# A change to a kernel

A Trainium2 kernel in raw Bass. Each change is traced through the code before it is run; then its result is given, and at the end why.

## The inputs

From the reference program:

~~~python
D_MODEL = 1024
BATCH = 1
SEQ = 512
DEPTH = 2
N_MIXERS = 2
RWKV_HEAD_SIZE = 64
RWKV_HEADS = D_MODEL // RWKV_HEAD_SIZE
DECAY_LORA = 64
AAA_LORA = 64
GATE_LORA = 160
GN_EPS = 64e-5
N_SHIFT_BRANCHES = 6
POOL_WINDOWS = (2, 4, 8, 16)
POOL_GROUPS = 4
POOL_GROUP_WIDTH = D_MODEL // POOL_GROUPS
PEER_HEADS = 8
N_KEYS = 128
N_EXPERTS = N_KEYS * N_KEYS
PEER_TOPK = 16
PEER_DK = 256
PEER_DK_HALF = PEER_DK // 2
PEER_BLOCK = 128
ALPHA = (2 * DEPTH) ** 0.25
BETA = (8 * DEPTH) ** -0.25
LN_EPS = 1e-5
N_MOD = 6
kernel_name = 'hybrid_rwkv7_pool_peer_deepnorm_adaln'
_drawn_inputs = setup_inputs
def setup_inputs(seed: int = 0) -> dict:
    key = jax.random.key(seed)
    ks = list(jax.random.split(key, 32))
    D = D_MODEL
    n_rwkv = (DEPTH + 1) // 2
    n_pool = DEPTH // 2
    H, N = RWKV_HEADS, RWKV_HEAD_SIZE
    return {
        'x': _normal(ks[0], (BATCH, SEQ, D), 1.0),
        'c': _normal(ks[1], (BATCH, D), 1.0),
        'ada_w': _normal(ks[2], (DEPTH, D, N_MOD * D), D ** -0.5),
        'ada_b': _normal(ks[3], (DEPTH, N_MOD * D), 0.02),
        'ln_g': 1.0 + _normal(ks[4], (DEPTH, 2, D), 0.05),
        'ln_b': _normal(ks[5], (DEPTH, 2, D), 0.02),
        'rw_mu': jax.random.uniform(ks[6], (n_rwkv, N_SHIFT_BRANCHES, D), jnp.float32),
        'rw_w_rkv': _normal(ks[7], (n_rwkv, 3, D, D), D ** -0.5),
        'rw_w0': jax.random.uniform(ks[8], (n_rwkv, D), jnp.float32, -6.0, -1.0),
        'rw_w1': _normal(ks[9], (n_rwkv, D, DECAY_LORA), 0.5 * D ** -0.5),
        'rw_w2': _normal(ks[10], (n_rwkv, DECAY_LORA, D), 0.5 * DECAY_LORA ** -0.5),
        'rw_a0': _normal(ks[11], (n_rwkv, D), 0.1),
        'rw_a1': _normal(ks[12], (n_rwkv, D, AAA_LORA), D ** -0.5),
        'rw_a2': _normal(ks[13], (n_rwkv, AAA_LORA, D), AAA_LORA ** -0.5),
        'rw_g1': _normal(ks[14], (n_rwkv, D, GATE_LORA), D ** -0.5),
        'rw_g2': _normal(ks[15], (n_rwkv, GATE_LORA, D), GATE_LORA ** -0.5),
        'rw_k_k': 0.85 + _normal(ks[16], (n_rwkv, D), 0.05),
        'rw_k_a': 1.0 + _normal(ks[17], (n_rwkv, D), 0.05),
        'rw_r_k': _normal(ks[18], (n_rwkv, H, N), 0.1),
        'rw_lnx_g': 1.0 + _normal(ks[19], (n_rwkv, D), 0.05),
        'rw_lnx_b': _normal(ks[20], (n_rwkv, D), 0.02),
        'rw_w_o': _normal(ks[21], (n_rwkv, D, D), BETA * D ** -0.5),
        'pl_w_in': _normal(ks[22], (n_pool, D, D), D ** -0.5),
        'pl_w_grp': _normal(ks[23], (n_pool, POOL_GROUPS, POOL_GROUP_WIDTH, POOL_GROUP_WIDTH), POOL_GROUP_WIDTH ** -0.5),
        'pl_scale': 1.0 + _normal(ks[24], (n_pool, D), 0.1),
        'pl_w_out': _normal(ks[25], (n_pool, D, D), BETA * D ** -0.5),
        'pe_w_q': _normal(ks[26], (DEPTH, D, PEER_HEADS * PEER_DK), D ** -0.5),
        'pe_keys': _normal(ks[27], (DEPTH, PEER_HEADS, 2, N_KEYS, PEER_DK_HALF), PEER_DK_HALF ** -0.5),
        'pe_u': _normal(ks[28], (DEPTH, N_EXPERTS, D), D ** -0.5),
        'pe_v': _normal(ks[29], (DEPTH, N_EXPERTS, D), BETA),
    }
def setup_inputs(seed=0):
    import zlib
    import numpy as np
    out = dict(_drawn_inputs(seed))
    spreads = {}
    factors = {'rw_w1': 2.95, 'rw_w2': 3.056, 'rw_a0': 3.197, 'rw_lnx_g': 3.126, 'rw_lnx_b': 4.54}
    for name, (base, spread) in spreads.items():
        noise = np.random.default_rng([zlib.crc32(name.encode()), seed]).standard_normal(out[name].shape)
        drawn = base * np.exp(spread * noise) if base else spread * noise
        out[name] = __import__('jax').numpy.asarray(drawn.astype(out[name].dtype))
    for name, factor in factors.items():
        out[name] = (out[name] * factor).astype(out[name].dtype)
    return out
~~~

## The kernel

This version passes the check below. Parts that the changes do not touch are left out, as marked.

~~~python
from contextlib import ExitStack
import concourse.bass as bass
from concourse import mybir
F32 = mybir.dt.float32
F32R = mybir.dt.float32r
U32 = mybir.dt.uint32
ALU = mybir.AluOpType
ACT = mybir.ActivationFunctionType
AX = mybir.AxisListType
P = 128
HEAD = 64
TOPK = 16
POOL_WINDOWS = (2, 4, 8, 16)
DEPTH = 2
# ... lines 15 to 17 left out
N_MOD = 6
LOG_DECAY = -float(2.718281828459045 ** -0.5)
LOWEST = -3.0e38
class Chain:
    def __init__(self, eng, sem, per=0):
        self.eng, self.sem, self.per, self.base, self.n, self.turn = eng, sem, per, 0, 0, None
# ... lines 24 to 26 left out
    def send(self, ins):
        ins.then_inc(self.sem, 1)
        self.n += 1
# ... lines 30 to 34 left out
    def enter(self, turn, first=0):
# ... lines 36 to 39 left out
def hold(eng, spare):
    eng.sem_inc(spare, 1)
def signals(nc, ctx, prefix):
    made = []
    def sem(name):
        made.append(nc.alloc_semaphore(prefix + name))
        return made[-1]
    def end():
        nc.clear_and_free_semaphores(made)
# ... lines 49 to 54 left out
    def __call__(self, name, shape, dtype=F32):
# ... lines 56 to 64 left out
FIRST_MODS = 2
BESIDE_PRODUCTS = DEPTH * N_MOD - FIRST_MODS
AT_COND, AT_BIAS = 88, 96
COLS = AT_BIAS + DEPTH * N_MOD * 8
SCAN_LEVELS = 5
HALF_P = P // 2
def scan_views(held):
    at, views = 0, {}
# ... lines 73 to 77 left out
def turn_x(pe, const, x_sb, banks, x_loaded, x_turned, h_made):
    TT, KT = x_sb.shape[1], x_sb.shape[2] // P
    for k in range(KT):
        if k >= 2:
            pe.wait_ge(h_made, k - 1)
        for t in range(TT):
            if k == 0 and x_loaded is not None:
                pe.wait_ge(x_loaded[t], 16)
            mm = pe.transpose(banks[k % 2][:, t * P:(t + 1) * P], x_sb[:, t, k * P:(k + 1) * P], const["ident"][:])
        mm.then_inc(x_turned, 1)
def modulate(nc, dve, const, layer, which, banks, hT, at, x_turned, h_made):
    KT, S = hT.shape[1], 512
    for k in range(KT):
        dve.wait_ge(x_turned, k + 1)
        col = (layer * N_MOD + which) * KT + k
        shift, scale = const["modT"][:, col:col + 1], const["modT"][:, col + KT:col + KT + 1]
        nc.vector.tensor_scalar(hT[:, k, at:at + S], banks[k % 2][:, 0:S], scale, shift, ALU.mult,
                                ALU.add).then_inc(h_made, 1)
def phase_rwkv_products(nc, const, arena, rw, xT, p, cols_in, const_in, heads_in, scan_in, ada, mod_rows):
    with ExitStack() as ctx:
        sem = signals(nc, ctx, "rwp_")
        KT, S = xT.shape[1], xT.shape[2]
        D = KT * P
        TT = S // P
        HALF = D // 2
        DL, AL, GL = p["w1"].shape[1], p["a1"].shape[1], p["g1"].shape[1]
        GR = GL - P
        NH = D // HEAD
        modT, ones = const["modT"], const["ones"]
        cols = const["cols"]
# ... lines 108 to 189 stand in the diff
            sp.wait_ge(held_loaded, 16)
            sp.wait_ge(rows_stored, 16)
# ... lines 192 to 198 stand in the diff
                pool.dma_start(mod_w[:, n % NM], ada[FIRST_MODS + n // KT, n % KT]).then_inc(mod_loaded[n % NM], 16)
        @block.vector
        def _(dve):
            v = nc.vector
            ch = Chain(dve, sem("dve"))
            v.memset(tw[DL:DL + 1, :], 1.0).then_inc(row_made, 1)
            v.memset(hT[:, :, 0:1], 0.0).then_inc(pad_made, 1)
# ... lines 206 to 241 stand in the diff
                if k == 0:
                    if n >= 2 * KT:
                        dve.wait_ge(mod_summed, n // KT - 1)
                    v.tensor_scalar(acc, mod_w[:, n % NM], cond[:, 0:1], None, ALU.mult).then_inc(mod_used, 1)
                else:
# ... lines 247 to 274 stand in the diff
            for layer in range(DEPTH):
                for n in (1, 4):
                    m = layer * N_MOD + n
                    if m >= FIRST_MODS:
                        of_m = modT[:, m * KT:(m + 1) * KT]
                        ch(v.tensor_scalar(of_m, of_m, 1.0, None, ALU.add))
            dve.wait_ge(raw_turned, 1)
# ... lines 282 to 294 stand in the diff
                for k in range(KT):
# ... lines 296 to 364 stand in the diff
                take(R0 + m, rw["rT"][:, m], ACT.Copy)
            for m in range(KT):
# ... lines 367 to 394 stand in the diff
    with ExitStack() as ctx:
        sem = signals(nc, ctx, "scan_")
        KT, TT = D // P, S // P
        NH = D // HEAD
        RH = NH // 2
        RT = RH * HEAD // P
        STREAMS, SH = 2, RH // 2
        RD = RH * HEAD
        H = HALF_P
        ROUNDS = 2 * TT
        CENTRE = -LOG_DECAY * P / 2
        LV = SCAN_LEVELS
        cols, ident = const["cols"], const["ident"]
        c_kk, c_ka, c_rk = cols[:, 64:72], cols[:, 72:80], cols[:, 80:88]
        held = scan_views(rw["held"])
        masks, pairs = held["masks"], held["pairs"]
        levels = held["levels"].rearrange("p (n q) -> p n q", q=H)
        n16, to_heads = rw["n16"], held["spread"][0:NH].rearrange("h (m q) -> h m q", q=P)
        half_of = [slice(0, H), slice(H, P)]
        other = [slice(H, P), slice(0, H)]
        AR = arena("AR", [P, KT, 2, P])
        BT, KS = arena("BT", [P, KT, P]), arena("KS", [P, KT, P])
# ... lines 417 to 452 left out
        yc_made, sq_made, var_made, dev_made = sem("yc"), sem("sq"), sem("var"), sem("dev")
        rstd_made, y_finished = sem("rstd"), sem("y_finished")
        wo_loaded = [sem(f"wo{k}_loaded") for k in range(KT)]
# ... lines 456 to 464 left out
        def finish_y(eng, ch, K):
# ... lines 466 to 472 left out
            eng.tensor_tensor(rw["g"][:, c, rd], rw["g"][:, c, rd], yc[:], ALU.mult).then_inc(y_finished, 1)
        @block.sync
        def _(sp):
# ... lines 476 to 480 left out
            for k in range(KT):
                sp.dma_start(w_o["raw"][:, k], w_out[k * P:(k + 1) * P, :]).then_inc(wo_loaded[k], 16)
        @block.gpsimd
        def _(pool):
            g = nc.gpsimd
            ch = Chain(pool, sem("pool"))
            def prepare_keys(K):
# ... lines 488 to 492 left out
                    ins = g.tensor_scalar(t0[:, m], rw["kT"][:, n, c * P:(c + 1) * P], c_kk[:, n:n + 1], None, ALU.mult)
# ... lines 494 to 498 left out
                    ins = g.tensor_scalar(factor[:, m], rw["aT"][:, n, c * P:(c + 1) * P], c_ka[:, n:n + 1], omka[:, n:n + 1],
                                          ALU.mult, ALU.add)
                ins.then_inc(factor_made, 1)
                pool.wait_ge(factor_made, 2 * K + 1)
                g.tensor_tensor(factor[:], factor[:], chunk("kT", K), ALU.mult).then_inc(factor_made, 1)
# ... lines 504 to 520 left out
            for k in range(SPLIT_EARLY):
                pool.wait_ge(wo_rounded, k + 1)
                g.tensor_tensor(w_o["lo"][:, k], w_o["raw"][:, k], w_o["hi"][:, k].bitcast(F32), ALU.subtract).then_inc(wo_split, 1)
        @block.vector
        def _(dve):
# ... lines 526 to 542 left out
                ch(v.tensor_tensor(t1[:], t0[:], chunk("aT", K), ALU.mult))
# ... lines 544 to 558 left out
            def take_pairs(K, s):
                mine = slice(SH * s, SH * s + SH)
                dve.wait_ge(m4_made, RH * K + SH * (s + 1))
                for h in range(2):
                    part = half_of[h]
                    ins = v.tensor_tensor(pm[part, mine], m4[part, K % 2, mine, part],
# ... lines 565 to 577 left out
            def take_variance(K):
                dve.wait_ge(sq_made, K + 1)
                ch(v.tensor_reduce(st2[:], heads(ysq[:]), AX.X, ALU.add))
                v.tensor_scalar(st2[:], st2[:], 1.0 / HEAD, GN_EPS, ALU.mult, ALU.add).then_inc(var_made, 1)
            def invert_deviation(K):
                dve.wait_ge(dev_made, K + 1)
                v.reciprocal(st2[:], st2[:]).then_inc(rstd_made, 1)
            def add_state(K):
# ... lines 586 to 588 left out
                for h in range(2):
                    part = half_of[h]
# ... lines 591 to 630 left out
        def _(act):
# ... lines 632 to 705 left out
        def _(pe):
# ... lines 707 to 721 left out
            def sum_bonus(K):
# ... lines 723 to 726 left out
                for m in range(RT):
                    for h in range(2):
                        part = half_of[h]
                        mm = pe.matmul(bonB[part, 2 * m:2 * m + 2], rkp[:, m, part], rk_sum[:, RT * r + m], start=True, stop=True,
                                       skip_group_check=True)
# ... lines 732 to 740 left out
            def begin(K, s):
                pe.wait_ge(m4_made, RH * K + SH * (s + 1))
                for b in range(2):
                    pe.matmul(XY[s][:, b, 0:SH * H], identR[:], eyeR[:].rearrange("p i q -> p (i q)"), start=True, stop=False,
                              skip_group_check=True)
                pe.wait_ge(pm_made, STREAMS * K + (s + 1))
                for i in range(SH):
                    j = SH * s + i
                    for h in range(2):
                        part = half_of[h]
                        pe.matmul(tB[s][part, 0, i], pm[part, j], ident[part, part], start=False, stop=True, skip_group_check=True)
                    for h in range(2):
                        part = half_of[h]
                        mm = pe.matmul(tB[s][other[h], 1, i], ident[part, part], pm[part, j], start=False, stop=True,
                                       skip_group_check=True)
                mm.then_inc(d_done, 1)
            def level(K, n):
                before = STREAMS * LV * K + STREAMS * n
                for s in range(STREAMS):
                    pe.wait_ge(d_taken, before + (s + 1))
                    for i in range(SH):
                        j = SH * s + i
                        for h in range(2):
                            part = half_of[h]
                            mm = pe.matmul(zb[s][other[h], i], m4[part, K % 2, j, part], tt[part, 0, j], start=True, stop=True,
                                           skip_group_check=True)
                    mm.then_inc(z_done, 1)
                for s in range(STREAMS):
                    pe.wait_ge(zs_made, before + (s + 1))
                    for i in range(SH):
                        j = SH * s + i
                        for h in range(2):
                            pe.matmul(tB[s][half_of[h], 0, i], tt[other[h], 1, j], zs[other[h], j], start=False, stop=True,
                                      skip_group_check=True)
# ... lines 775 to 912 left out
def load_norm_rows(sp, kept, layer, which, mod_rows, ln_g, ln_b, loaded):
    D = ln_g.shape[0]
# ... lines 915 to 923 left out
    v, D = nc.vector, nt["square"].shape[1]
# ... lines 925 to 928 left out
    ch(v.scalar_tensor_tensor(out=t, in0=x, scalar=ALPHA, in1=t, op0=ALU.mult, op1=ALU.add, accum_out=total))
    v.tensor_scalar(nt["mean"][:, i:i + 1], total, -1.0 / D, None, ALU.mult).then_inc(nt["mean_made"], 1)
def norm_dev(nc, act, nt, i, t):
    a, D = nc.scalar, nt["square"].shape[1]
# ... lines 933 to 943 left out
    ch(v.scalar_tensor_tensor(out=t, in0=t, scalar=mean, in1=g_row[:], op0=ALU.add, op1=ALU.mult))
    v.scalar_tensor_tensor(out=x, in0=t, scalar=dev, in1=b_row[:], op0=ALU.mult, op1=ALU.add).then_inc(nt["normed"], 1)
SPLIT_EARLY = 5
def phase_mixer_out(nc, const, arena, kept, y_rows, w, x, load_norm):
    with ExitStack() as ctx:
        sem = signals(nc, ctx, "out0_")
        xt, gate, g_row, b_row = kept["x"], kept["gate"], kept["g_row"], kept["b_row"]
        TT, D = xt.shape[1], xt.shape[2]
        KT, S = D // P, TT * P
        nt = norm_tiles(arena, sem, D, TT)
        yhi, ylo = arena("yhi", [P, KT, S], F32R), arena("ylo", [P, KT, S], F32R)
        ps = ctx.enter_context(nc.psum_tensor("out0_ps", [P, 6, 512], F32))
        tb, yb = [ps[:, b] for b in (4, 5)], [ps[:, 0:2], ps[:, 2:4]]
        of_tile = [b.rearrange("p a q -> p (a q)") for b in yb]
        rows_loaded, x_loaded = sem("rows_loaded"), sem("x_loaded")
# ... lines 959 to 1021 left out
def phase_pool_mixer(nc, const, arena, base, kept, w_in, load_norm, p):
    with ExitStack() as ctx:
        sem = signals(nc, ctx, "pool_")
        xt, gate, g_row, b_row = kept["x"], kept["gate"], kept["g_row"], kept["b_row"]
        TT, D = xt.shape[1], xt.shape[2]
        KT, S = D // P, TT * P
# ... lines 1028 to 1031 left out
        arena = Arena(nc, "pool", w_in["end"], arena.end)
# ... lines 1033 to 1037 left out
        hT, lo = arena("hT", [P, KT, S]), Arena(nc, "poolhlo", h_at, arena.end)("lo", [P, KT, S], F32R)
# ... lines 1039 to 1044 left out
        ps = ctx.enter_context(nc.psum_tensor("pool_ps", [P, 8, 512], F32))
        ring, xb, cb = [ps[:, b] for b in range(KT)], [ps[:, 4], ps[:, 5]], ps[:, 6]
# ... lines 1047 to 1049 left out
        w_loaded = [sem(f"w{k}_loaded") for k in range(KT)]
        scale_turned, scale_made, counted = sem("scale_turned"), sem("scale"), sem("counted")
        x_turned, h_made, hi_made, lo_made = sem("x_turned"), sem("h_made"), sem("hi"), sem("lo")
        product_done, z_made, p_made = sem("product"), sem("z_made"), sem("p_made")
# ... lines 1054 to 1161 left out
            def make_h(k):
                dve.wait_ge(x_turned, k + 1)
                col = N_MOD * KT + k
                shift, by = const["modT"][:, col:col + 1], const["modT"][:, col + KT:col + KT + 1]
                v.tensor_scalar(hT[:, k], xb[k % 2], by, shift, ALU.mult, ALU.add).then_inc(h_made, 1)
# ... lines 1167 to 1219 left out
NU, NH, NL = 6, 3, 4
# ... lines 1221 to 1229 left out
def phase_peer(nc, const, arena, kept, pe_t, name, layer, w_q, keysT, uT, u_rows, v_tab, v_rows, mod_rows, w_dram, gelu_dram,
               load_norm, dst, w_next=None):
    with ExitStack() as ctx:
        sem = signals(nc, ctx, name + "_")
        x_sb = kept["x"]
        TT, D = x_sb.shape[1], x_sb.shape[2]
        KT, S = D // P, TT * P
# ... lines 1237 to 1242 left out
        GROUPS = P // G
# ... lines 1244 to 1248 left out
        HALF, HALF_TILES, PIECES = GROUPS // 2, BLOCK_TILES // 2, 4
# ... lines 1250 to 1286 left out
        hT, wq = early("hT", [P, KT, S]), early("wq", [P, 2, KT, 2 * P])
# ... lines 1288 to 1291 left out
        sc, rest = early("sc", [P, 2, TT, P]), kept["g_row"][:].rearrange("p (s t k) -> p s t k", t=TT, k=P)
# ... lines 1293 to 1312 left out
        acc = ctx.enter_context(nc.psum_tensor(f"{name}_acc", [P, TT, D], F32))
# ... lines 1314 to 1320 left out
        w_loaded = [sem("w0_loaded"), sem("w1_loaded")]
# ... lines 1322 to 1342 left out
        with nc.Block() as block:
# ... lines 1344 to 1515 left out
            def _(act):
# ... lines 1517 to 1551 left out
                def take_v(q, turns, e):
                    act.wait_ge(v_loaded[q % NU], 16 * (TURN // NU) * turns + 16 * (q // NU) + 16)
                    if q >= NH:
                        act.wait_ge(out_done, e - (NH - 1))
                    a.activation(vhi[:, q % NH], vr[:, q % NU], ACT.Copy).then_inc(vhi_made, 1)
# ... lines 1557 to 1612 left out
            def _(pool):
# ... lines 1614 to 1638 left out
                for k in range(KT):
                    pool.wait_ge(hhi_made, k + 1)
                    g.tensor_tensor(hlo[:, k], hT[:, k], hhi[:, k].bitcast(F32), ALU.subtract).then_inc(hlo_made, 1)
# ... lines 1642 to 1657 left out
                for e in range(ET):
                    q = e % NU
                    pool.wait_ge(vhi_made, e + 1)
                    g.tensor_tensor(vlo[:, q], vr[:, q], vhi[:, e % NH].bitcast(F32), ALU.subtract).then_inc(vlo_made, 1)
# ... lines 1662 to 1670 left out
            def _(dve):
# ... lines 1672 to 1681 left out
                def add_row(s):
# ... lines 1683 to 1687 left out
                    v.scalar_tensor_tensor(out=acc_g, in0=row[:, s % NG], scalar=p_g[:, s:s + 1], in1=acc_g, op0=ALU.mult,
                                           op1=ALU.add).then_inc(acc_made, 1)
# ... lines 1690 to 1706 left out
                for n in range(HEADS):
# ... lines 1708 to 1715 left out
                    first = val[:, 0].unsqueeze(3).to_broadcast([P, TT, TOPK, TOPK])
# ... lines 1717 to 1735 left out
                    v.tensor_scalar(idx[:, col], idx_f[:], float(layer * ET * P), None, ALU.add).then_inc(idx_made, 1)
                v.sem_inc(all_less, 1)
# ... lines 1738 to 1765 left out
                def weigh(e):
                    dve.wait_ge(gl_loaded[e % NU], 16 * (e // NU + 1))
                    dve.wait_ge(wt_loaded[e % NU // 2], 16 * (e // NU + 1))
                    if e >= NH:
                        dve.wait_ge(plo_made, e - NH + 1)
                    parts = lambda x: x.rearrange("p (b t) -> p b t", t=P // 2)
                    v.tensor_tensor(parts(pf[e % NH]), parts(gl[:, e % NU]), wt[:, e % NU // 2, :, e % 2], ALU.mult).then_inc(pf_made, 1)
                def low_p(e):
                    dve.wait_ge(phi_made, e + 1)
                    v.tensor_tensor(plo[:, e % NH], pf[e % NH], phi[:, e % NH].bitcast(F32), ALU.subtract).then_inc(plo_made, 1)
# ... lines 1776 to 1803 left out
def hybrid_trunk(nc, x, xT, ada, ln_g, ln_b, cols_in, const_in, heads_in, scan_in, rw_w_rkv, rw_w0, rw_w1, rw_w2, rw_a1, rw_a2,
# ... lines 1805 to 1807 left out
    S, D = x.shape
    KT, TT = D // P, S // P
# ... lines 1810 to 1815 left out
    made = fixed("made", [P, 3 * P])
    const = dict(made=made, ident=made[:, 0:P], ones=made[:, P:2 * P], iota=made[:, 2 * P:3 * P],
                 cols=fixed("cols", [P, COLS]), cond=fixed("cond", [P, KT]),
# ... lines 1819 to 1823 left out
    rw = {n: rwa(n, [P, KT, S]) for n in ("rT", "kT", "aT")}
    rw.update({n: rwa(n, [P, TT, D]) for n in ("s", "v", "g")})
    rw.update(n16=rwa("n16", [D // HEAD, S]), held=rwa("held", [P, 2304]))
    pr = dict(w0=rw_w0[0], w_rkv=rw_w_rkv[0], w1=rw_w1[0], w2=rw_w2[0], a1=rw_a1[0],
              a2=rw_a2[0], g1=rw_g1[0], g2=rw_g2[0], lnx_g=rw_lnx_g[0], lnx_b=rw_lnx_b[0])
# ... lines 1829 to 1840 left out
    def peer(layer, dst, w_next=None):
# ... lines 1842 to 1848 left out
_INS = ["x", "xT", "ada", "ln_g", "ln_b", "cols", "const", "heads", "scan", "rw_w_rkv", "rw_w0", "rw_w1", "rw_w2", "rw_a1", "rw_a2",
        "rw_g1", "rw_g2", "rw_lnx_g", "rw_lnx_b", "rw_w_o", "pl_w_in", "pl_w_grp", "pl_scale", "pl_w_out",
        "pe_wqP", "pe_keysT", "pe_uT", "pe_u", "pe_v"]
def constants(np):
    p, q = np.arange(P)[:, None], np.arange(P)[None, :]
    half, j = p % HALF_P, np.arange(HALF_P)[None, :]
    one = lambda x: np.broadcast_to(x, np.broadcast_shapes(x.shape, (P, 1))).astype(np.float32)
    heads = np.concatenate([one(np.arange(16)[None, :] == 2 * m + p // HEAD) for m in range(8)], 1)
    made = np.concatenate([one(p == q), np.ones((P, P), np.float32), np.broadcast_to(q, (P, P)).astype(np.float32)], 1)
    masks = np.concatenate([one(q > p), one(q >= p), one(q > p), one(q >= p)], 1)
    sums = np.concatenate([one(q >= p), one(q > p)], 1)
    levels = []
    for n in range(1, SCAN_LEVELS + 1):
        block = 1 << n
        levels.append(one((half // (2 * block) == j // (2 * block)) & (half % (2 * block) >= block) & (j % (2 * block) < block)))
    spread_ = np.concatenate([one((p < 16) & (p == 2 * m + q // HEAD)) for m in range(8)], 1)
    scan = np.concatenate([masks, sums, one(half == j), one((half % 2 == 0) & (j == half + 1))] + levels + [spread_], 1)
    return made, heads, scan
def laid_out(np, inputs):
    made = dict(inputs)
    of = lambda n: np.asarray(inputs[n])
    columns = lambda a: a.reshape(-1, P).T
# ... lines 1871 to 1876 stand in the diff
    L, D, _ = w_q.shape
    H = keys.shape[1]
    made["pe_wqP"] = w_q.reshape(L, D // P, P, H, 2 * P).transpose(0, 3, 2, 1, 4)
    made["pe_keysT"] = keys.reshape(L, 2 * H, P, P).transpose(0, 3, 1, 2)
    made["pe_u"], made["pe_v"] = u.reshape(-1, D), of("pe_v").reshape(-1, D)
    made["pe_uT"] = u.reshape(L, -1, P, D // P, P).transpose(0, 1, 4, 3, 2)
    return made
def kernel(**inputs):
    import numpy as np
    import concourse.bacc as bacc
    from concourse.bass_utils import run_bass_kernel_spmd
    nc = bacc.Bacc("TRN2", target_bir_lowering=False, num_devices=1)
    arrays, args = {}, []
    inputs = laid_out(np, inputs)
    for name in _INS:
        a = np.ascontiguousarray(inputs[name])
        arrays[f"in_{name}"] = a
        args.append(nc.dram_tensor(f"in_{name}", a.shape, mybir.dt.from_np(a.dtype), kind="ExternalInput").ap())
    args.append(nc.dram_tensor("out", arrays["in_x"].shape, F32, kind="ExternalOutput").ap())
    hybrid_trunk(nc, *args)
    r = run_bass_kernel_spmd(nc, [arrays], core_ids=[0])
    return r.results[0]["out"]
~~~

## The check

Each version is built for the chip and then run in the instruction-level simulator with its race detector on. The run must end, and the outputs must be finite and agree with the reference within bounds. A version can fail by a data race, a semaphore race, a deadlock, NaN or inf, wrong values, a read of memory that it has not written, or a refusal by the build. The simulator fills memory that was never written with NaN and refuses most reads of bytes that still belong to an earlier tile. The race detector takes semaphore waits and drains, with what follows from them, as order. Queue order serves between TensorE's matmuls and transposes, except in the row-tile case below; on another engine it does not order a compute instruction's write after an earlier compute instruction's read, whatever the distance. It also counts as data races, when nothing orders them, two engines on one PSUM bank and 32-partition quadrant, reads included; two matmuls from different row tiles of one tiling mode into one bank and quadrant; and two Pool instructions in which different Q7 cores both read or both write the same 16 partitions, the cores being counted from each operand's start partition. A wait on an engine's compute instruction covers its earlier compute instructions. Most reads of SBUF or PSUM bytes last written under another tensor's name are refused, padding included.

## Change 1, to the kernel above

~~~diff
--- before.py
+++ after.py
@@ -108,82 +108,97 @@
         cond, biasT, raw = const["cond"], cols[:, AT_BIAS:COLS], const["mod_raw"]
         hT = arena("hT", [P, KT, S + 1])
         xs = arena("xs", [P, 2, KT, S])
-        w = arena("w", [P, 2, KT, HALF])
+        OWN, MORE = KT, TT
+        w_own = arena("w", [P, OWN, D])
+        w = [w_own[:, n] for n in range(OWN)] + [rw["s"][:, n] for n in range(MORE)]
         tw, ta, tg = arena("tw", [DL + 1, S]), arena("ta", [AL, S]), arena("tg", [P, 2, S])
         sq, sig, mu1 = arena("sq", [P, 2, S]), arena("sig", [P, KT]), arena("mu1", [P, 48])
-        mod_acc, to_sum = arena("mod_acc", [P, D]), arena("to_sum", [P, KT, NH])
+        mod_acc, to_sum, bias1 = arena("mod_acc", [P, D]), arena("to_sum", [P, KT, NH]), arena("bias1", [P, 2 * KT])
         held = rw["held"]
         w1 = held[:, 0:KT * DL].rearrange("p (k e) -> p k e", e=DL)
         a1 = held[:, KT * DL:KT * (DL + AL)].rearrange("p (k e) -> p k e", e=AL)
         g1 = held[:, KT * (DL + AL):KT * (DL + AL + GL)].rearrange("p (k e) -> p k e", e=GL)
-        NF = 2 * KT * S // D
-        first_w = xs[:].rearrange("p a k s -> p (a k s)").rearrange("p (n d) -> p n d", d=D)
-        first_acc = w[:, 1].rearrange("p k s -> p (k s)").rearrange("p (n d) -> p n d", d=D)
+        NF = 4
+        first_w = [rw[n][:].rearrange("p k s -> p (k s)")[:, 2 * D * b:2 * D * b + 2 * D].rearrange("p (m k q) -> p m k q", m=2, q=P)
+                   for n in ("kT", "aT") for b in range(2)]
+        first_acc = [sq[:, b, 0:2 * P].rearrange("p (m q) -> p m q", q=P) for b in range(2)]
         mod_w = rw["g"]
         NM = mod_w.shape[1]
         mod_sum = [mod_acc[:], rw["aT"][:].rearrange("p k s -> p (k s)")[:, 0:D]]
         raw_rows = sq[0:modT.shape[1], 0, 0:P]
-        low = w[:, 0].rearrange("p k s -> p (k s)")
-        w2, a2, g2a, g2b = (low[0:DL + 1, 0:D], low[0:AL, D:2 * D], low[:, 2 * D:3 * D], low[0:GR, 3 * D:4 * D])
-        banks = [ctx.enter_context(nc.psum_tensor(f"rwp_ps{i}", [P, 512], F32)) for i in range(7)]
-        ring, mod_bank, norm_bank = banks[0:4], banks[4], banks[5]
-        first_sums = banks[6]
+        w2, a2, g2a, g2b = w[0][0:DL + 1, :], w[1][0:AL, :], w[2], w[3][0:GR, :]
+        RING = 6
+        ps = ctx.enter_context(nc.psum_tensor("rwp_ps", [P, 8, 512], F32))
+        ring, mod_bank, norm_bank = [ps[:, b] for b in range(RING)], ps[:, 6], ps[:, 7]
+        AT_FIRST = BESIDE_PRODUCTS * KT
+        first_sums = mod_bank[:, AT_FIRST:AT_FIRST + 2 * KT].rearrange("p (m k) -> p m k", k=KT)
         cols_loaded, const_loaded, held_loaded = sem("cols_loaded"), sem("const_loaded"), sem("held_loaded")
         x_loaded = [sem(f"x{k}_loaded") for k in range(KT)]
         sig_made, cond_made, mu1_made = sem("sig"), sem("cond"), sem("mu1")
         first_loaded = [sem(f"first{n}_loaded") for n in range(NF)]
-        first_used, first_made, first_summed, mods_made = sem("first_used"), sem("first_made"), sem("first_summed"), sem("mods")
+        first_step, first_summed, shifts_made = sem("first_step"), sem("first_summed"), sem("shifts")
         mod_loaded = [sem(f"mod{n}_loaded") for n in range(NM)]
         mod_used, mod_summed, raw_made = sem("mod_used"), sem("mod_summed"), sem("raw_made")
         raw_turned, rows_made, rows_stored = sem("raw_turned"), sem("rows_made"), sem("rows_stored")
         h_made, pad_made, row_made = sem("h_made"), sem("pad_made"), sem("row_made")
-        w_loaded, lora_loaded = [sem("w0_loaded"), sem("w1_loaded")], sem("lora_loaded")
+        w_loaded, lora_loaded, low_loaded = [sem(f"w{n}_loaded") for n in range(OWN + MORE)], sem("lora_loaded"), sem("low_loaded")
         part_made, xs_made, product_done, evacuated = sem("part_made"), sem("xs_made"), sem("product_done"), sem("evacuated")
         sq_made, norm_step, norm_max, norm_root = sem("sq"), sem("norm_step"), sem("norm_max"), sem("norm_root")
         R0, K0, V0 = 0, KT, 2 * KT
-        TW = V0 + 2 * TT
-        S0 = TW + 1
-        TA = S0 + 2 * TT
-        A0 = TA + 1
-        TG = A0 + KT
-        G0 = TG + 2
-        END = G0 + 2 * TT
-        last_use = [K0, V0, TW, S0, A0, G0]
-        sums_before = {5: 0, K0 + 1: 1, K0 + 3: 2, K0 + 6: 3, V0: 4, V0 + 2: 5, V0 + 4: 6, V0 + 6: 7, TW: 8, TA: 9}
-        assert len(sums_before) == BESIDE_PRODUCTS
-        mods_after = {1: 3, 2: 3, 3: 4}
+        TW = V0 + RING
+        V6 = TW + 1
+        S0 = V6 + KT - RING
+        TG = S0 + 2 * TT
+        TA = TG + 2
+        GA = TA + 1
+        A0 = GA + TT
+        GB = A0 + KT
+        END = GB + TT
+        xs_order = (0, 1, 2, 3, 5, 4)
+        slot_of = {0: 0, 1: 1, 2: 0, 3: 1, 5: 1, 4: 0}
+        free_after = {2: K0, 3: V0, 5: TW + 1, 4: S0}
+        mods_after = {1: 2, 2: 4, 3: 2, 4: 2}
         assert sum(mods_after.values()) == BESIDE_PRODUCTS
+        def w_at(n, k):
+            at = KT * n + k
+            return at % (OWN + MORE), 16 * (at // (OWN + MORE) + 1)
         block = ctx.enter_context(nc.Block())
         @block.sync
         def _(sp):
-            def load_first(n):
-                if n >= NF:
-                    sp.wait_ge(first_used, n - NF + 1)
-                sp.dma_start(first_w[:, n % NF], ada[n // KT, n % KT]).then_inc(first_loaded[n % NF], 16)
+            def load_first(k):
+                if k >= NF:
+                    sp.wait_ge(first_step, KT * (k - NF + 1))
+                for m in range(2):
+                    sp.dma_start(first_w[k % NF][:, m].rearrange("p k q -> p (k q)"), ada[m, k]).then_inc(first_loaded[k % NF], 16)
+            def load_w(n, k):
+                slot, _ = w_at(n, k)
+                sp.dma_start(w[slot], p["w_rkv"][n][k * P:(k + 1) * P, :]).then_inc(w_loaded[slot], 16)
             sp.dma_start(cols[:], cols_in).then_inc(cols_loaded, 16)
-            for n in range(NF):
-                load_first(n)
+            load_first(0)
             sp.dma_start(const["made"][:], const_in).then_inc(const_loaded, 16)
+            for k in range(KT):
+                if k + 1 < KT:
+                    load_first(k + 1)
+                sp.dma_start(hT[:, k, 1:S + 1], xT[:, k]).then_inc(x_loaded[k], 16)
+                load_w(0, k)
+            for k in range(MORE):
+                load_w(1, k)
             sp.dma_start(to_sum[:].rearrange("p m h -> p (m h)"), heads_in).then_inc(const_loaded, 16)
-            for k in range(KT):
-                sp.dma_start(hT[:, k, 1:S + 1], xT[:, k]).then_inc(x_loaded[k], 16)
-            for n in range(NF, FIRST_MODS * KT):
-                load_first(n)
-            src = [p["w_rkv"][n // 2].rearrange("(k p) e -> p k e", p=P)[:, :, (n % 2) * HALF:(n % 2 + 1) * HALF] for n in range(6)]
-            sp.dma_start(w[:, 0], src[0]).then_inc(w_loaded[0], 16)
-            sp.wait_ge(first_summed, 1)
-            sp.dma_start(w[:, 1], src[1]).then_inc(w_loaded[1], 16)
             for t, name in ((w1, "w1"), (a1, "a1"), (g1, "g1")):
                 sp.dma_start(t, p[name].rearrange("(k p) e -> p k e", p=P)).then_inc(lora_loaded, 16)
-            for n in range(2, 6):
-                sp.wait_ge(product_done, (n - 1) * 4)
-                sp.dma_start(w[:, n % 2], src[n]).then_inc(w_loaded[n % 2], 16)
-            sp.wait_ge(product_done, 5 * 4)
-            sp.dma_start(w2[0:DL], p["w2"]).then_inc(w_loaded[0], 16)
-            sp.dma_start(w2[DL:DL + 1], p["w0"].rearrange("(a d) -> a d", a=1)).then_inc(w_loaded[0], 16)
+            sp.wait_ge(product_done, K0)
+            for k in range(MORE, KT):
+                load_w(1, k)
+            for k in range(KT - MORE):
+                load_w(2, k)
+            sp.wait_ge(product_done, V0)
+            for k in range(KT - MORE, KT):
+                load_w(2, k)
+            sp.dma_start(w2[0:DL], p["w2"]).then_inc(low_loaded, 16)
+            sp.dma_start(w2[DL:DL + 1], p["w0"].rearrange("(a d) -> a d", a=1)).then_inc(low_loaded, 16)
             for dst, s in ((a2, p["a2"]), (g2a, p["g2"][0:P, :]), (g2b, p["g2"][P:GL, :])):
-                sp.dma_start(dst, s).then_inc(w_loaded[0], 16)
-            sp.wait_ge(product_done, G0)
+                sp.dma_start(dst, s).then_inc(low_loaded, 16)
+            sp.wait_ge(product_done, TA + 1)
             sp.dma_start(held[:, 0:scan_in.shape[1]], scan_in).then_inc(held_loaded, 16)
             sp.wait_ge(rows_made, 1)
             sp.dma_start(mod_rows.rearrange("(m p) -> m p", p=P), raw_rows).then_inc(rows_stored, 16)
@@ -192,7 +207,7 @@
             sp.wait_ge(const_loaded, 32)
         @block.gpsimd
         def _(pool):
-            pool.wait_ge(first_used, NF)
+            pool.wait_ge(first_step, KT * 6)
             for n in range(BESIDE_PRODUCTS * KT):
                 if n >= NM:
                     pool.wait_ge(mod_used, n - NM + 1)
@@ -206,36 +221,41 @@
             dve.wait_ge(sig_made, 1)
             v.tensor_tensor(cond[:], cols[:, AT_COND:AT_BIAS], sig[:], ALU.mult).then_inc(cond_made, 1)
             v.tensor_scalar(mu1[:], cols[:, 0:48], -1.0, 1.0, ALU.mult, ALU.add).then_inc(mu1_made, 1)
+            ch.send(v.tensor_copy(bias1[:, 0:KT], biasT[:, 0:KT]))
+            ch(v.tensor_scalar(bias1[:, KT:2 * KT], biasT[:, KT:2 * KT], 1.0, None, ALU.add))
             dve.wait_ge(cond_made, 1)
-            for n in range(FIRST_MODS * KT):
-                m, k = n // KT, n % KT
-                dve.wait_ge(first_loaded[n % NF], 16 * (n // NF + 1))
-                if k == 0:
-                    ch(v.tensor_scalar(first_acc[:, m], first_w[:, n % NF], cond[:, 0:1], None, ALU.mult))
-                    v.sem_inc(first_used, 1)
-                else:
-                    v.scalar_tensor_tensor(out=first_acc[:, m], in0=first_w[:, n % NF], scalar=cond[:, k:k + 1],
-                                           in1=first_acc[:, m], op0=ALU.mult, op1=ALU.add).then_inc(first_used, 1)
-                    dve.wait_ge(first_used, n + 1)
-            dve.wait_ge(first_summed, 1)
-            two = FIRST_MODS * KT
-            ch(v.tensor_copy(raw[:, 0:two], first_sums[:, 0:two]))
-            ch(v.tensor_tensor(modT[:, 0:two], raw[:, 0:two], biasT[:, 0:two], ALU.add))
-            ch(v.tensor_scalar(modT[:, KT:two], modT[:, KT:two], 1.0, None, ALU.add))
             dve.wait_ge(pad_made, 1)
             dve.wait_ge(mu1_made, 1)
+            bias_of = bias1[:].rearrange("p (m k) -> p m k", k=KT)
+            shift_of = modT[:, 0:2 * KT].rearrange("p (m k) -> p m k", k=KT)
+            def sum_first(k):
+                acc = first_acc[k % 2]
+                dve.wait_ge(first_loaded[k % NF], 32 * (k // NF + 1))
+                if k >= 2:
+                    dve.wait_ge(first_summed, k - 1)
+                for i in range(KT):
+                    part = first_w[k % NF][:, :, i]
+                    if i == 0:
+                        v.tensor_scalar(acc, part, cond[:, 0:1], None, ALU.mult).then_inc(first_step, 1)
+                    else:
+                        dve.wait_ge(first_step, KT * k + i)
+                        v.scalar_tensor_tensor(out=acc, in0=part, scalar=cond[:, i:i + 1], in1=acc, op0=ALU.mult,
+                                               op1=ALU.add).then_inc(first_step, 1)
             def make_h(k):
+                dve.wait_ge(first_summed, k + 1)
+                v.tensor_tensor(shift_of[:, :, k:k + 1], first_sums[:, :, k:k + 1], bias_of[:, :, k:k + 1], ALU.add).then_inc(shifts_made, 1)
+                dve.wait_ge(shifts_made, k + 1)
                 dve.wait_ge(x_loaded[k], 16)
                 v.tensor_scalar(hT[:, k, 1:S + 1], hT[:, k, 1:S + 1], modT[:, KT + k:KT + k + 1], modT[:, k:k + 1], ALU.mult,
                                 ALU.add).then_inc(h_made, 1)
-            def shift_part(n, k):
+            def shift_part(i, n, k):
                 dve.wait_ge(h_made, k + 1)
-                v.tensor_scalar(xs[:, n % 2, k], hT[:, k, 0:S], cols[:, n * KT + k:n * KT + k + 1], None,
+                v.tensor_scalar(xs[:, slot_of[n], k], hT[:, k, 0:S], cols[:, n * KT + k:n * KT + k + 1], None,
                                 ALU.mult).then_inc(part_made, 1)
-            def own_part(n, k):
-                dve.wait_ge(part_made, n * KT + k + 1)
-                v.scalar_tensor_tensor(out=xs[:, n % 2, k], in0=hT[:, k, 1:S + 1], scalar=mu1[:, n * KT + k:n * KT + k + 1],
-                                       in1=xs[:, n % 2, k], op0=ALU.mult, op1=ALU.add).then_inc(xs_made, 1)
+            def own_part(i, n, k):
+                dve.wait_ge(part_made, i * KT + k + 1)
+                v.scalar_tensor_tensor(out=xs[:, slot_of[n], k], in0=hT[:, k, 1:S + 1], scalar=mu1[:, n * KT + k:n * KT + k + 1],
+                                       in1=xs[:, slot_of[n], k], op0=ALU.mult, op1=ALU.add).then_inc(xs_made, 1)
             def add_mod(n):
                 k, acc = n % KT, mod_sum[n // KT % 2]
                 dve.wait_ge(mod_loaded[n % NM], 16 * (n // NM + 1))
@@ -247,28 +267,37 @@
                     dve.wait_ge(mod_used, n)
                     v.scalar_tensor_tensor(out=acc, in0=mod_w[:, n % NM], scalar=cond[:, k:k + 1], in1=acc, op0=ALU.mult,
                                            op1=ALU.add).then_inc(mod_used, 1)
+            sum_first(0)
+            for k in range(KT):
+                if k + 1 < KT:
+                    sum_first(k + 1)
+                make_h(k)
+                shift_part(0, 0, k)
+                own_part(0, 0, k)
+            dve.wait_ge(first_step, KT * KT)
             mods = 0
-            for n in range(6):
-                if n >= 2:
-                    dve.wait_ge(product_done, last_use[n - 2])
-                for k in range(KT + 2):
-                    if n == 0 and k < KT:
-                        make_h(k)
-                    if 0 < k < KT + 1:
-                        shift_part(n, k - 1)
-                    if k >= 2:
-                        own_part(n, k - 2)
-                for _ in range(mods_after.get(n, 0) * KT):
-                    add_mod(mods)
-                    mods += 1
-                if n == 4:
+            for i, n in enumerate(xs_order):
+                if n in free_after:
+                    dve.wait_ge(product_done, free_after[n])
+                if i > 0:
+                    for k in range(KT + 1):
+                        if k < KT:
+                            shift_part(i, n, k)
+                        if k >= 1:
+                            own_part(i, n, k - 1)
+                if n == 3:
                     n16 = rw["n16"]
                     dve.wait_ge(norm_step, KT)
                     v.tensor_scalar(n16[:], norm_bank[0:NH, :], 1e-24, None, ALU.max).then_inc(norm_max, 1)
                     dve.wait_ge(norm_root, 1)
                     ch(v.reciprocal(n16[:], n16[:]))
+                for _ in range(mods_after.get(n, 0) * KT):
+                    add_mod(mods)
+                    mods += 1
             dve.wait_ge(mod_summed, BESIDE_PRODUCTS)
-            ch(v.tensor_copy(raw[:, two:], mod_bank[:, 0:BESIDE_PRODUCTS * KT]))
+            two = FIRST_MODS * KT
+            ch.send(v.tensor_copy(raw[:, two:], mod_bank[:, 0:BESIDE_PRODUCTS * KT]))
+            ch(v.tensor_copy(raw[:, 0:two], mod_bank[:, AT_FIRST:AT_FIRST + two]))
             v.tensor_tensor(raw[:], raw[:], biasT, ALU.add).then_inc(raw_made, 1)
             dve.wait_ge(raw_made, 1)
             ch(v.tensor_copy(modT[:, two:], raw[:, two:]))
@@ -282,13 +311,6 @@
             v.tensor_copy(raw_rows, mod_bank[0:modT.shape[1], 0:P]).then_inc(rows_made, 1)
         @block.tensor
         def _(pe):
-            pe.wait_ge(const_loaded, 32)
-            pe.wait_ge(first_used, FIRST_MODS * KT)
-            for m in range(FIRST_MODS):
-                for k in range(KT):
-                    mm = pe.matmul(first_sums[:, m * KT + k:m * KT + k + 1], first_acc[:, m, k * P:(k + 1) * P], ones[:, 0:1],
-                                   start=True, stop=True)
-            mm.then_inc(first_summed, 1)
             count = [0]
             def sum_mod(n):
                 pe.wait_ge(mod_used, KT * (n + 1))
@@ -296,69 +318,121 @@
                     mm = pe.matmul(mod_bank[:, n * KT + k:n * KT + k + 1], mod_sum[n % 2][:, k * P:(k + 1) * P], ones[:, 0:1],
                                    start=True, stop=True)
                 mm.then_inc(mod_summed, 1)
+            def sum_first(k):
+                pe.wait_ge(first_step, KT * (k + 1))
+                for m in range(2):
+                    mm = pe.matmul(first_sums[:, m, k:k + 1], first_acc[k % 2][:, m], ones[:, 0:1], start=True, stop=True)
+                mm.then_inc(first_summed, 1)
+            def room(n):
+                if n >= RING:
+                    pe.wait_ge(evacuated, n - RING + 1)
+                return ring[n % RING]
             def product(width, terms):
                 n = count[0]
-                if n in sums_before:
-                    sum_mod(sums_before[n])
-                if n >= len(ring):
-                    pe.wait_ge(evacuated, n - len(ring) + 1)
-                out = ring[n % len(ring)][0:width, :]
+                out = room(n)[0:width, :]
                 for j, (lhsT, rhs) in enumerate(terms):
-                    if n == 0:
-                        pe.wait_ge(xs_made, j + 1)
                     mm = pe.matmul(out, lhsT, rhs, start=(j == 0), stop=(j == len(terms) - 1))
                 mm.then_inc(product_done, 1)
                 count[0] += 1
+            def term(n, k, m):
+                at, _ = w_at(n, k)
+                x = xs[:, slot_of[n], k]
+                if n < 2:
+                    return w[at][:, m * P:(m + 1) * P], x
+                half, t = divmod(m, TT)
+                return x[:, t * P:(t + 1) * P], w[at][:, half * HALF:(half + 1) * HALF]
+            def step(n, k):
+                at, loaded = w_at(n, k)
+                pe.wait_ge(w_loaded[at], loaded)
+                pe.wait_ge(xs_made, KT * n + k + 1)
+                for m in range(RING):
+                    out = room(KT * n + m) if k == 0 else ring[(KT * n + m) % RING]
+                    mm = pe.matmul(out, *term(n, k, m), start=(k == 0), stop=(k == KT - 1), skip_group_check=True)
+                    if k == KT - 1:
+                        mm.then_inc(product_done, 1)
+                        count[0] += 1
+            def rest(n, m):
+                product(P, [term(n, k, m) for k in range(KT)])
             def sum_squares(m):
                 pe.wait_ge(sq_made, m + 1)
                 pe.matmul(norm_bank[0:NH, :], to_sum[:, m], sq[:, m % 2], start=(m == 0),
                           stop=(m == KT - 1)).then_inc(norm_step, 1)
-            for n in range(2):
-                if n == 1:
-                    pe.wait_ge(xs_made, 2 * KT)
-                for m in range(KT):
-                    h = 2 * n + m // 4
-                    pe.wait_ge(w_loaded[h % 2], 16 * (h // 2 + 1))
-                    product(P, [(w[:, h % 2, k, (m % 4) * P:(m % 4 + 1) * P], xs[:, n % 2, k]) for k in range(KT)])
-                    if n == 1 and m >= 2:
-                        sum_squares(m - 2)
-            pe.wait_ge(xs_made, 3 * KT)
-            for half in range(2):
-                pe.wait_ge(w_loaded[half], 16 * 3)
-                for t in range(TT):
-                    product(P, [(xs[:, 0, k, t * P:(t + 1) * P], w[:, half, k]) for k in range(KT)])
-                    if half == 0 and t < 2:
-                        sum_squares(KT - 2 + t)
+            pe.wait_ge(const_loaded, 16)
+            sum_first(0)
+            for k in range(KT):
+                if k + 1 < KT:
+                    sum_first(k + 1)
+                step(0, k)
+            rest(0, 6)
+            rest(0, 7)
+            sums_in = {(1, 3): 0, (1, 6): 1, (2, 1): 3, (2, 4): 4, (2, 6): 5}
+            for k in range(KT):
+                if (1, k) in sums_in:
+                    sum_mod(sums_in[1, k])
+                step(1, k)
+            pe.wait_ge(const_loaded, 32)
+            sum_squares(0)
+            sum_squares(1)
+            rest(1, 6)
+            sum_squares(2)
+            sum_squares(3)
+            sum_mod(2)
+            rest(1, 7)
+            sum_squares(4)
+            sum_squares(5)
+            for k in range(KT):
+                if (2, k) in sums_in:
+                    sum_mod(sums_in[2, k])
+                step(2, k)
+                if k == 0:
+                    sum_squares(6)
+                    sum_squares(7)
             pe.wait_ge(lora_loaded, 48)
             pe.wait_ge(xs_made, 4 * KT)
-            product(DL, [(w1[:, k], xs[:, 1, k]) for k in range(KT)])
-            pe.wait_ge(w_loaded[0], 16 * 8)
+            product(DL, [(w1[:, k], xs[:, slot_of[3], k]) for k in range(KT)])
+            rest(2, 6)
+            sum_mod(6)
+            rest(2, 7)
+            assert count[0] == S0
+            pe.wait_ge(low_loaded, 16 * 5)
             pe.wait_ge(row_made, 1)
             pe.wait_ge(evacuated, TW + 1)
             for half in range(2):
                 for t in range(TT):
                     product(P, [(tw[:, t * P:(t + 1) * P], w2[:, half * HALF:(half + 1) * HALF])])
+            sum_mod(7)
             pe.wait_ge(xs_made, 5 * KT)
-            product(AL, [(a1[:, k], xs[:, 0, k]) for k in range(KT)])
+            product(P, [(g1[:, k, 0:P], xs[:, slot_of[5], k]) for k in range(KT)])
+            product(GR, [(g1[:, k, P:GL], xs[:, slot_of[5], k]) for k in range(KT)])
+            pe.wait_ge(xs_made, 6 * KT)
+            product(AL, [(a1[:, k], xs[:, slot_of[4], k]) for k in range(KT)])
+            def gates(half):
+                for t in range(TT):
+                    cs = slice(half * HALF, (half + 1) * HALF)
+                    product(P, [(tg[:, 0, t * P:(t + 1) * P], g2a[:, cs]), (tg[0:GR, 1, t * P:(t + 1) * P], g2b[:, cs])])
+            pe.wait_ge(evacuated, TG + 2)
+            gates(0)
+            sum_mod(8)
             pe.wait_ge(evacuated, TA + 1)
             for m in range(KT):
                 product(P, [(a2[:, m * P:(m + 1) * P], ta[:])])
-            pe.wait_ge(xs_made, 6 * KT)
-            product(P, [(g1[:, k, 0:P], xs[:, 1, k]) for k in range(KT)])
-            product(GR, [(g1[:, k, P:GL], xs[:, 1, k]) for k in range(KT)])
+            sum_mod(9)
+            gates(1)
+            assert count[0] == END
             pe.wait_ge(raw_made, 1)
             pe.transpose(mod_bank[0:modT.shape[1], 0:P], raw[:], const["ident"][:]).then_inc(raw_turned, 1)
-            pe.wait_ge(evacuated, TG + 2)
-            for half in range(2):
-                for t in range(TT):
-                    cs = slice(half * HALF, (half + 1) * HALF)
-                    product(P, [(tg[:, 0, t * P:(t + 1) * P], g2a[:, cs]), (tg[0:GR, 1, t * P:(t + 1) * P], g2b[:, cs])])
-            assert count[0] == END
         @block.scalar
         def _(act):
             def take(n, out, func, width=P, bias=0.0):
                 act.wait_ge(product_done, n + 1)
-                nc.scalar.activation(out, ring[n % len(ring)][0:width, :], func, bias=bias).then_inc(evacuated, 1)
+                nc.scalar.activation(out, ring[n % RING][0:width, :], func, bias=bias).then_inc(evacuated, 1)
+            def take_v(j):
+                half, t = divmod(j, TT)
+                n = V0 + j if j < RING else V6 + j - RING
+                take(n, rw["v"][:, t, half * HALF:(half + 1) * HALF], ACT.Copy)
+            def take_gates(half):
+                for t in range(TT):
+                    take((GA, GB)[half] + t, rw["g"][:, t, half * HALF:(half + 1) * HALF], ACT.Copy)
             act.wait_ge(cols_loaded, 16)
             nc.scalar.activation(sig[:], cols[:, AT_COND:AT_BIAS], ACT.Sigmoid).then_inc(sig_made, 1)
             for m in range(KT):
@@ -367,28 +441,28 @@
                 act.wait_ge(product_done, K0 + m + 1)
                 if m >= 2:
                     act.wait_ge(norm_step, m - 1)
-                nc.scalar.activation(sq[:, m % 2], ring[(K0 + m) % len(ring)][:], ACT.Square,
+                nc.scalar.activation(sq[:, m % 2], ring[(K0 + m) % RING], ACT.Square,
                                      scale=cols[:, 64 + m:65 + m]).then_inc(sq_made, 1)
                 take(K0 + m, rw["kT"][:, m], ACT.Copy)
-            for half in range(2):
-                for t in range(TT):
-                    take(V0 + half * TT + t, rw["v"][:, t, half * HALF:(half + 1) * HALF], ACT.Copy)
+            for j in range(RING):
+                take_v(j)
+            take(TW, tw[0:DL], ACT.Tanh, DL)
+            for j in range(RING, KT):
+                take_v(j)
             act.wait_ge(norm_max, 1)
             nc.scalar.activation(rw["n16"][:], rw["n16"][:], ACT.Sqrt).then_inc(norm_root, 1)
-            take(TW, tw[0:DL], ACT.Tanh, DL)
             for half in range(2):
                 for t in range(TT):
                     take(S0 + half * TT + t, rw["s"][:, t, half * HALF:(half + 1) * HALF], ACT.Sigmoid)
+            take(TG, tg[:, 0], ACT.Sigmoid)
+            take(TG + 1, tg[0:GR, 1], ACT.Sigmoid, GR)
             take(TA, ta[:], ACT.Copy, AL)
+            act.wait_ge(mod_used, BESIDE_PRODUCTS * KT)
+            take_gates(0)
             act.wait_ge(mod_summed, BESIDE_PRODUCTS)
             for m in range(KT):
                 take(A0 + m, rw["aT"][:, m], ACT.Sigmoid, bias=cols[:, 56 + m:57 + m])
-            take(TG, tg[:, 0], ACT.Sigmoid)
-            take(TG + 1, tg[0:GR, 1], ACT.Sigmoid, GR)
-            act.wait_ge(mod_used, BESIDE_PRODUCTS * KT)
-            for half in range(2):
-                for t in range(TT):
-                    take(G0 + half * TT + t, rw["g"][:, t, half * HALF:(half + 1) * HALF], ACT.Copy)
+            take_gates(1)
 def spread(cols, n):
     return cols.unsqueeze(2).to_broadcast([P, cols.shape[1], n])
 def phase_rwkv_scan(nc, const, arena, rw, p, D, S, w_o, w_out):
@@ -1871,6 +1945,8 @@
     x, ada = of("x")[0], of("ada_w")
     made["xT"] = x.T.reshape(-1, P, x.shape[0]).transpose(1, 0, 2)
     made["ada"] = ada.reshape(DEPTH, -1, P, N_MOD, x.shape[1]).transpose(0, 3, 1, 2, 4).reshape(DEPTH * N_MOD, -1, P, x.shape[1])
+    first = made["ada"][:FIRST_MODS].reshape(FIRST_MODS, -1, P, x.shape[1] // P, P).transpose(0, 3, 2, 1, 4)
+    made["ada"] = np.concatenate([first.reshape(made["ada"][:FIRST_MODS].shape), made["ada"][FIRST_MODS:]])
     made["cols"] = np.concatenate([columns(of(n)) for n in ("rw_mu", "rw_w0", "rw_a0", "rw_k_k", "rw_k_a", "rw_r_k", "c", "ada_b")], 1)
     made["const"], made["heads"], made["scan"] = constants(np)
     w_q, keys, u = (np.asarray(inputs[n]) for n in ("pe_w_q", "pe_keys", "pe_u"))
~~~

### Trace

1. The hunks, in the diff's order.
 - Buffers: `w` becomes 8 own slots of [128,1024] plus 4 slots in `rw["s"]`. `first_w` moves into `kT`/`aT`, `first_acc` into `sq`, and `bias1` is new. PSUM becomes one 8-bank tensor: ring in banks 0-5, `mod_bank` 6, `norm_bank` 7. `first_sums` moves into `mod_bank` columns 80-95.
 - Semaphores and numbering: `first_step`, `shifts_made` and `low_loaded` are new, and there are 12 `w_loaded`. Products are renumbered, with new `xs_order`, `slot_of`, `free_after` and `mods_after`.
 - SP: first loads, x and weights are interleaved.
 - Pool: the start wait becomes `first_step >= 48`.
 - DVE: `sum_first(k)`/`make_h(k)` are pipelined per k, and the norm block now precedes the mods.
 - PE: `sum_first`, `step`, `rest`, and sums placed between products.
 - ACT: order of takes changed.
 - Host: the first two `ada` blocks are laid out again.

2. Numbers. KT=8, TT=4, RING=6. K0=8, V0=16, TW=22, V6=23, S0=25, TG=33, TA=35, GA=36, A0=40, GB=48, END=52. PE's counts: 8+8+6, then DL (22), rest(2,6) (23), rest(2,7) (24), so 25=S0. The assert holds.

3. Weight slots. Does a load overwrite a slot still being read? `w_at` gives n=0 slots 0-7, n=1 slots 8-11 then 0-3, n=2 slots 4-11. `load_w(1,4..7)` and `load_w(2,0..3)` follow `product_done >= 8`, so every n=0 read is over. `load_w(2,4..7)` and `w2`, `a2`, `g2` follow 16, so n=1 is over. ACT's first write to `rw["s"]` waits for 26, after rest(2,7). `step` waits 16 or 32 per slot and each load is alone on its semaphore. This place holds.

4. First loads. Each slot receives two DMAs, and DVE waits 32*(k//4+1). The reload of k=4 waits `first_step >= 8`, when sum_first(0) has finished reading. Byte owners: `first_w` is written and read under `kT`/`aT`. ACT writes `kT` only after products that depend on all sums. `mod_sum[1]` in `aT` is written after `dve.wait_ge(first_step, KT * KT)`. Closed.

5. `first_acc` reuse. Slot k%2 is rewritten by DVE after `first_summed >= k-1`, that is, after PE read k-2. ACT's Square into `sq` follows product 8, which is behind every PE `sum_first`. Closed.

6. `first_sums` in bank 6: can PE write the bank while DVE reads it? DVE issues, for k=0: sum_first(0), sum_first(1), then make_h(0), which does `dve.wait_ge(first_summed, k + 1)`, value 1, and then reads `first_sums[:, :, 0:1]` on all 128 partitions.
 - PE issues sum_first(0), then for k=0 sum_first(1): `pe.wait_ge(first_step, KT * (k + 1))`, value 16, and then two matmuls into `first_sums[:, m, 1:2]`, the same bank and all four quadrants.
 - The sixteenth `first_step` comes from the last accumulate of DVE's sum_first(1), which stands before make_h(0). So PE is released without any wait on make_h(0)'s read. DVE's wait of 1 is met by sum_first(0) alone, so the read is not held until sum_first(1) has finished either.
 - In between DVE has no wait on `first_summed >= 2`; that appears in make_h(1) and in sum_first(3). PE has no wait on `shifts_made` at all, and step(0,0), whose `xs_made` wait would cover the read, comes after sum_first(1).
 - The Trainium skill's PSUM page says two engines on one bank and quadrant at the same time collide even at different columns, reads included, and that the guard must be by bank. The columns being disjoint therefore does not help.
 - Middle trip k=3: make_h(3) reads after `first_summed >= 4`; PE sum_first(4) goes at `first_step >= 40`, again signalled before make_h(3). Last pair: make_h(6) against sum_first(7). For k=7 there is no later sum, and sum_mod(0) waits on `mod_used`, incremented after make_h(7), so that one is ordered.
 - Finding: seven unordered pairs, on every run.

7. Ring. `step` opens six groups in six banks; room(8) waits evacuated 3, bank 2, whose last product is number 2. Separate banks keep `first_mm` clears apart. Each `start=True` in bank 6 clears bits only, and every group there is a single matmul. Fine.

8. xs slots. n=2 waits 8, n=3 waits 16, n=5 waits 23 (the DL product was the last reader of slot 1), n=4 waits 25. PE's `xs_made` counts 8 to 48 match `xs_order`. Fine.

9. Mods against sums: does any wait circle? Mods 0,1 follow n=1 and 2-5 follow n=2; PE takes 0 and 1 in step(1,·), 2 after rest(1,6), 3,4,5 in step(2,·). These advance.
 - Mods 6 and 7 come in n=3, now after the norm block, which does `dve.wait_ge(norm_root, 1)`.
 - ACT signals `norm_root` after `for j in range(RING, KT): take_v(j)`, whose last trip waits `product_done >= 25`.
 - Product 24 is rest(2,7), which PE issues after `sum_mod(6)`, waiting `mod_used >= 56`.
 - `mod_used` stands at 48 until DVE passes the norm block. DVE waits for ACT, ACT for PE, PE for DVE: a cycle with no exit.

10. Host layout. `first` reshapes to [m, kt, p, kd, q] and transposes to [m, kd, p, kt, q], so `ada[m,k]` holds output block k with all input blocks i. `part = first_w[..][:, :, i]` with `cond[:, i]` matches. Values agree.

11. Weighing. Two faults stand. The cycle in step 9 is reached only around product 24, after all of the n=0, n=1 and most n=2 work. The bank conflict in step 6 is met with the second column sum, before the first product, and it is unordered on every schedule. A detector that judges by waits reports it there, so a data race is forecast as the first failure, with the hang behind it should the race go unreported until the end.

Verdict before the run: it fails with a data race (chance of passing: 3 in 100).

### Result

The version failed with a data race.

~~~text
PsumBankConflict: PSUM bank conflict (core 0): PE WRITE(rwp_ps) and the earlier DVE READ(rwp_ps) both use PSUM bank 6, partitions 0-31, and nothing orders them: the earlier instruction is DVE instruction #23 and engine PE is only synchronized with DVE instructions through #22.
Prior Instruction I-354 : DVE TensorTensor wait:S[rwp_first_summed]>=1 out=[dt.float32@const_modT_52_set:[[96, 128], [8, 2]]] in=[dt.float32@rwp_ps_set+3152:[[4096, 128], [8, 2]], dt.float32@rwp_bias1_73_set:[[16, 128], [8, 2]]] op=AluOpType.add  update:S[rwp_shifts]++1
Current Instruction I-958 :  PE Matmult wait:S[rwp_first_step]>=16 out=[dt.float32@rwp_ps_set+3153:[[4096, 128], [1, 1]]] in=[dt.float32@const_made_49_set+128:[[384, 128], [1, 1]], dt.float32@rwp_sq_68_set+512:[[1024, 128], [1, 128]]] start_tensor_calc=True stop_tensor_calc=True tile_size=(128, 128) tile_position=(0, 0) 
~~~

## Trying a fix

Step 6 found this: PE `I-958`, waiting `first_step` 16, is `sum_first(1)`; DVE `I-354`, waiting `first_summed` 1, is `make_h(0)`. PE needs `shifts_made`. Step 9's norm cycle is mended too, and another: product 46 needs `evacuated` 41, while ACT awaits `sum_mod(9)` behind it.

~~~diff
--- before.py
+++ after.py
@@ -286,4 +286,7 @@
                         if k >= 1:
                             own_part(i, n, k - 1)
+                for _ in range(mods_after.get(n, 0) * KT):
+                    add_mod(mods)
+                    mods += 1
                 if n == 3:
                     n16 = rw["n16"]
@@ -292,7 +295,4 @@
                     dve.wait_ge(norm_root, 1)
                     ch(v.reciprocal(n16[:], n16[:]))
-                for _ in range(mods_after.get(n, 0) * KT):
-                    add_mod(mods)
-                    mods += 1
             dve.wait_ge(mod_summed, BESIDE_PRODUCTS)
             two = FIRST_MODS * KT
@@ -321,4 +321,6 @@
             def sum_first(k):
                 pe.wait_ge(first_step, KT * (k + 1))
+                if k > 0:
+                    pe.wait_ge(shifts_made, k)
                 for m in range(2):
                     mm = pe.matmul(first_sums[:, m, k:k + 1], first_acc[k % 2][:, m], ones[:, 0:1], start=True, stop=True)
@@ -414,8 +416,8 @@
             gates(0)
             sum_mod(8)
+            sum_mod(9)
             pe.wait_ge(evacuated, TA + 1)
             for m in range(KT):
                 product(P, [(a2[:, m * P:(m + 1) * P], ta[:])])
-            sum_mod(9)
             gates(1)
             assert count[0] == END
~~~

Each column sum now follows the previous PSUM read, and DVE's sum for k needs only first_summed k-1, so no cycle forms. Mods 6 and 7 need six earlier sums, all before sum_mod(6), so the norm wait can end. sum_mod(9) needs mod_used 80, which DVE reaches with mod_summed 8; ACT can then free the ring for product 46. The main risk is a later fault that stopped runs hid, or an interaction with a left-out line. Chance of passing: 85 in 100.

The patched version passed the check.

The run confirms that the patched version passes the check; it was not run on a chip. The patch cures the fault with one needed wait. It gives up PE's sum for k+1 beside DVE's read for k, an overlap that one bank cannot allow; DVE's own lookahead stays. The two changes against deadlock rest on recounting, since no run stopped there and none tested either alone. The printed lines show no further place to mend.

## Why change 1 failed

The rule that decides is that of bank and quadrant: two engines there need an order whatever the columns, reads included. It stands in the check and on the PSUM page of the Trainium skill.

The earlier kernel kept the first sums in a bank of their own. PE issued all 16 matmuls and signalled once, and DVE read only after that, so no write of these sums was left to meet the read.

A run on a chip would be harmed if the two overlap: the skill page gives `PSUM_COLLISION`, status 1004 and wrong read data. Whether they overlap on a chip is not run.

The trace in hindsight. The forecast was right. Step 6 decided it, with the very pair, waits and bank of the message.

Step 8, "PE's `xs_made` counts 8 to 48": PE's waits start at 1, in `step(0, 0)`.

Step 11, "Two faults stand": there are three. The trace missed the wait around product 46, which the cause in the try names. ACT takes product 40 only after `mod_summed >= 10`, and PE issued `sum_mod(9)` after product 47.

Step 9's cycle recounts correctly: 56 needed, 48 given. The patched version has neither cycle: the norm block follows the mods loop, and `sum_mod(9)` precedes products 40 to 47.

The failing run settles step 6 only. The passing run shows that the three changes together suffice, not that either deadlock would have come.

To carry over. When a batched reduction in PSUM is pipelined so that the matmul of column k+1 is released before the Vector read of column k, check that waits order the two, one way or the other, wherever they share a bank and quadrant, since disjoint columns do not separate them.
